# A change to a kernel

A Trainium2 kernel in Tile. Each change is traced through the code before it is run; then its result is given, and at the end why.

## The inputs

From the reference program:

~~~python
D_MODEL = 1024
BATCH = 1
SEQ = 1024
DEPTH = 1
ATT_HEADS = 8
ATT_KV_HEADS = 2
ATT_HEAD_DIM = 64
ATT_GROUP = ATT_HEADS // ATT_KV_HEADS
WINDOW = 128
ATT_BLOCK = 128
RET_HEADS = 4
RET_KEY_DIM = 128
RET_VAL_DIM = 256
RET_CHUNK = 128
D_FF = -(-8 * D_MODEL // (3 * 256)) * 256
EPS = 1e-6
ATT_Q_W = ATT_HEADS * ATT_HEAD_DIM
ATT_KV_W = ATT_KV_HEADS * ATT_HEAD_DIM
RET_QK_W = RET_HEADS * RET_KEY_DIM
RET_V_W = RET_HEADS * RET_VAL_DIM
IN_WIDTHS = (ATT_Q_W, ATT_KV_W, ATT_KV_W, RET_QK_W, RET_QK_W, RET_V_W, RET_V_W, D_MODEL, D_MODEL)
D_IN = sum(IN_WIDTHS)
HEAD_DIM = 64
D_MIX = D_MODEL
D_ATTN = D_MIX // 2
D_SGU = D_MIX - D_ATTN
N_ATTN_HEADS = D_ATTN // HEAD_DIM
N_SGU_GROUPS = D_SGU // HEAD_DIM
SGU_GROUP_DIM = D_SGU // N_SGU_GROUPS
D_IN_PROJ = 3 * D_ATTN + 2 * D_SGU
DILATED_BRANCHES = ((128, 1), (512, 4), (2048, 16))
SGU_CHUNK = 128
D_FF_2 = 4 * D_MODEL
N_REL_BUCKETS = 32
REL_MAX_DISTANCE = 1024
RMS_EPS = 1e-6
LN_EPS = 1e-5
NEG_INF = -1e30
def setup_inputs(seed=0):
    out = dict(first_inputs(seed))
    for name, value in second_inputs(seed + 1).items():
        if name != "x":
            out[name + "_2"] = value
    return out
def setup_inputs(seed=0):
    import zlib
    import numpy as np
    out = dict(_drawn_inputs(seed))
    spreads = {}
    factors = {'norm_mix': 2.763,
     'att_sinks': 28.688,
     'ret_gn_gain': 6.773,
     'norm_ffn': 3.451,
     'sgu_ln_b_2': 5.431}
    for name, (base, spread) in spreads.items():
        noise = np.random.default_rng([zlib.crc32(name.encode()), seed]).standard_normal(out[name].shape)
        drawn = base * np.exp(spread * noise) if base else spread * noise
        out[name] = __import__('jax').numpy.asarray(drawn.astype(out[name].dtype))
    for name, factor in factors.items():
        out[name] = (out[name] * factor).astype(out[name].dtype)
    return out
~~~

## The kernel

This version passes the check below. Parts that the changes do not touch are left out, as marked.

~~~python
from collections import deque
from contextlib import ExitStack
import numpy as np
import concourse.bass as bass
import concourse.tile as tile
from concourse import mybir
from concourse._compat import with_exitstack
F32 = mybir.dt.float32
F32R = mybir.dt.float32r
I32 = mybir.dt.int32
AF = mybir.ActivationFunctionType
ALU = mybir.AluOpType
PSUM = bass.MemoryType.PSUM
DRAM = bass.MemoryType.DRAM
P = 128
D = 1024
SEQ = 1024
NT = SEQ // P
DFF = 2816
DFF2 = 4096
EPS = 1e-6
LN_EPS = 1e-5
BIG = 3.0e38
O_AQ, O_AK, O_AV, O_RQ, O_RK, O_RV, O_RG, O_GA, O_GR = 0, 512, 640, 768, 1280, 1792, 2816, 3840, 4864
RET_LOG_G = np.log(1.0 - np.exp2(-5.0 - np.arange(4, dtype=np.float64)))
L_CLS = 512
L_BAND = 384
L_BIAS = L_CLS + L_BAND
# ... lines 29 to 48 left out
    def bucket(rel):
        n = np.abs(rel)
        nf = np.maximum(n, 1).astype(np.float32)
        large = 8 + (np.log(nf / np.float32(8)) / np.float32(np.log(128.0)) * np.float32(8)).astype(np.int32)
        large = np.minimum(large, 15)
        return np.where(rel > 0, 16, 0) + np.where(n < 8, n, large)
# ... lines 55 to 65 left out
            onehot[bucket(np.array(dl)), L_CLS + kk] = 1.0
            row[L_CLS + kk] = 0.0
    c["c_onehot"] = onehot
    c["c_row"] = row
    return c
class Act:
    def __init__(self, k, name, nkt):
        self.k, self.name, self.nkt = k, name, nkt
        self.t = {}
    def pair(self, kp, half):
        if (kp, half) not in self.t:
            self.t[(kp, half)] = (
                self.k.S(f"{self.name}h{kp}_{half}", [P, 2, 512], F32R),
                self.k.S(f"{self.name}l{kp}_{half}", [P, 2, 512], F32R),
            )
        return self.t[(kp, half)]
    def half(self, kt, half):
        h, l = self.t[(kt // 2, half)]
        return h[:, kt % 2, :], l[:, kt % 2, :]
    def tok(self, kt, t):
        h, l = self.t[(kt // 2, t // 4)]
        o = (t % 4) * P
        return h[:, kt % 2, o : o + P], l[:, kt % 2, o : o + P]
class Kern:
    NS = 44
    def __init__(self, ctx, tc, a):
        self.tc, self.nc, self.a = tc, tc.nc, a
        self.cp = ctx.enter_context(tc.tile_pool(name="cp", bufs=1))
        self.sp = ctx.enter_context(tc.tile_pool(name="sp", bufs=self.NS))
        self.rp = ctx.enter_context(tc.tile_pool(name="rp", bufs=2))
        self.hp = ctx.enter_context(tc.tile_pool(name="hp", bufs=5))
        self.mp = ctx.enter_context(tc.tile_pool(name="mp", bufs=24))
        self.pm = ctx.enter_context(tc.tile_pool(name="pm", bufs=5, space=PSUM))
        self.pt = ctx.enter_context(tc.tile_pool(name="pt", bufs=2, space=PSUM))
        self.pv = ctx.enter_context(tc.tile_pool(name="pv", bufs=1, space=PSUM))
        self.dp = ctx.enter_context(tc.tile_pool(name="dp", bufs=1, space=DRAM))
        self.n = 0
        self.pend, self.act = deque(), []
        self.chunks, self.pieces = [], []
        self.raw, self.raw_next, self.raw_live = {}, 0, 0
        self.n_split, self.n_used = 0, 0
        self.ready = {}
        self.ahead = 1
    def nm(self, s):
        self.n += 1
        return f"{s}_{self.n}"
    def S(self, name, shape=(P, 1024), dt=F32):
        return self.sp.tile(list(shape), dt, tag="s", name=self.nm(name))
    def H(self, name, shape=(P, 512), dt=F32):
        return self.hp.tile(list(shape), dt, tag="h", name=self.nm(name))
    def M(self, name, n):
        return self.mp.tile([P, 8], F32, tag="m", name=self.nm(name))[:, :n]
    def PM(self, name):
        return self.pm.tile([P, 512], F32, tag="mm", name=self.nm(name))
    def PS(self, name):
        return self.PM(name)
    def PT(self, name):
        return self.pt.tile([P, 4, P], F32, tag="tp", name=self.nm(name))
    def PV(self, name):
        return self.pv.tile([P, 512], F32, tag="pv", name=self.nm(name))
    def pump(self, new=1):
        for g in list(self.act):
            try:
                next(g)
            except StopIteration:
                self.act.remove(g)
        for _ in range(new):
            if not self.pend:
                break
            g = self.pend.popleft()
            try:
                next(g)
                self.act.append(g)
            except StopIteration:
                pass
    def drain(self, new=1):
        while self.pend or self.act:
            self.pump(new)
    def add_chunk(self, loads):
        self.chunks.append({"loads": loads, "left": 0})
        return len(self.chunks) - 1
    def add_piece(self, key, ck, shape, src):
        self.chunks[ck]["left"] += 1
        self.pieces.append((key, ck, shape, src))
    def load_raw(self, upto):
        while self.raw_next < len(self.chunks) and self.raw_next <= upto and self.raw_live < 2:
            ck = self.raw_next
            r = self.rp.tile([P, 2048], F32, tag="raw", name=self.nm("raw"))
            for dst, src in self.chunks[ck]["loads"]:
                self.nc.sync.dma_start(dst(r), src)
            self.raw[ck] = r
            self.raw_next += 1
            self.raw_live += 1
# ... lines 159 to 174 left out
    def tick(self):
        if self.n_split < len(self.pieces) and self.n_split - self.n_used < self.ahead:
            self.split_next()
    def get(self, key):
        while key not in self.ready:
            self.split_next()
        self.n_used += 1
        return self.ready.pop(key)
    def w_cols(self, w, kt0, nkt, c0, ncol):
        v = w[kt0 * P : (kt0 + nkt) * P, c0 : c0 + ncol].rearrange("(k p) c -> p k c", p=P)
        return (lambda r: r[:, : nkt * ncol].rearrange("p (k c) -> p k c", k=nkt)), v
    def t_chunk(self, w, c0, keys, kt0=0, nkt=8):
        ncol = P * len(keys)
        ck = self.add_chunk([self.w_cols(w, kt0, nkt, c0, ncol)])
        for u, key in enumerate(keys):
            def src(hi, lo, r, u=u):
                return hi, lo, r[:, : nkt * ncol].rearrange("p (k c) -> p k c", k=nkt)[:, :, u * P : (u + 1) * P]
            self.add_piece(key, ck, [P, nkt, P], src)
    def t2_chunk(self, wa, ca, wb, cb, keys):
        def load(s):
            return lambda r: r.rearrange("p (k s c) -> p k s c", k=8, s=2)[:, :, s, :]
        va = wa[:, ca : ca + P].rearrange("(k p) c -> p k c", p=P)
        vb = wb[:, cb : cb + P].rearrange("(k p) c -> p k c", p=P)
        ck = self.add_chunk([(load(0), va), (load(1), vb)])
        for u, key in enumerate(keys):
            def src(hi, lo, r, u=u):
                return hi, lo, r.rearrange("p (k s c) -> p k s c", k=8, s=2)[:, :, u, :]
            self.add_piece(key, ck, [P, 8, P], src)
    def m_chunk(self, w, kt0, nkt, c0, ncol, keys):
        ck = self.add_chunk([self.w_cols(w, kt0, nkt, c0, ncol)])
        n = nkt // len(keys)
        for u, key in enumerate(keys):
            def src(hi, lo, r, u=u):
                return hi, lo, r[:, : nkt * ncol].rearrange("p (k c) -> p k c", k=nkt)[:, u * n : (u + 1) * n, :]
            self.add_piece(key, ck, [P, n, ncol], src)
    def t_group(self, ps, w, X, half, kts, wk0=0, cs=0):
        nc = self.nc
        hi, lo = w
        n = len(kts)
        for i, kt in enumerate(kts):
            xh, xl = X.half(kt, half)
            wh, wl = hi[:, i + wk0, cs : cs + P], lo[:, i + wk0, cs : cs + P]
            nc.tensor.matmul(ps, wh, xh, start=(i == 0), stop=False)
            nc.tensor.matmul(ps, wh, xl, start=False, stop=False)
            nc.tensor.matmul(ps, wl, xh, start=False, stop=(i == n - 1))
    def t_unit(self, w, X, evac, kts=range(8)):
        for half in range(2):
            ps = self.PM("mm")
            self.t_group(ps, w, X, half, kts)
            self.tick()
            evac(half, ps)
            self.pump()
    def m_group(self, ps, X, t, ws):
        nc = self.nc
        n = len(ws)
        for i, (kt, wh, wl) in enumerate(ws):
            xh, xl = X.tok(kt, t)
            nc.tensor.matmul(ps, xh, wh, start=(i == 0), stop=False)
            nc.tensor.matmul(ps, xh, wl, start=False, stop=False)
            nc.tensor.matmul(ps, xl, wh, start=False, stop=(i == n - 1))
    def rstd(self, ssq, n, scale, eps):
        nc = self.nc
        v, s, r, u, w = (self.M(x, n) for x in ("rv", "rs", "rr", "ru", "rw"))
        ec = self.eps_col[eps]
        if n == 1:
            nc.scalar.activation(s, ssq, AF.Sqrt, bias=ec, scale=scale)
            nc.scalar.activation(v, ssq, AF.Identity, bias=ec, scale=scale)
            nc.vector.reciprocal(r, s)
            nc.scalar.activation(u, r, AF.Square)
            nc.scalar.activation(u, u, AF.Copy, scale=v)
            nc.scalar.activation(u, u, AF.Identity, bias=self.eps_col[1.5], scale=-0.5)
            nc.scalar.activation(w, u, AF.Copy, scale=r)
            return w
        nc.vector.tensor_scalar(v, ssq, scale, eps, op0=ALU.mult, op1=ALU.add)
        nc.scalar.activation(s, v, AF.Sqrt)
        nc.vector.reciprocal(r, s)
        nc.vector.tensor_tensor(u, r, r, ALU.mult)
        nc.vector.tensor_tensor(u, u, v, ALU.mult)
        nc.vector.tensor_scalar(u, u, -0.5, 1.5, op0=ALU.mult, op1=ALU.add)
        nc.vector.tensor_tensor(w, r, u, ALU.mult)
        return w
    def to_feat(self, xn, X, t):
        nc = self.nc
        o = (t % 4) * P
        for q in range(2):
            tp = self.PT("tp")
            for s in range(4):
                kt = 4 * q + s
                nc.tensor.transpose(tp[:, s, :], xn[:, kt * P : (kt + 1) * P], self.ident)
            for e in range(2):
                h, l = X.pair(2 * q + e, t // 4)
                nc.scalar.copy(h[:, :, o : o + P], tp[:, 2 * e : 2 * e + 2, :])
                nc.vector.tensor_tensor(
                    l[:, :, o : o + P], tp[:, 2 * e : 2 * e + 2, :], h[:, :, o : o + P].bitcast(F32), ALU.subtract)
    def norm_chain(self, xt, t, g_bc, X):
        nc = self.nc
        xn = self.S("xn")
        ssq = self.M("ssq", 1)
        nc.scalar.activation(xn, xt, AF.Square, accum_out=ssq)
        r = self.rstd(ssq, 1, 1.0 / D, EPS)
        nc.vector.scalar_tensor_tensor(xn, xt, r, g_bc, op0=ALU.mult, op1=ALU.mult)
        yield
        self.to_feat(xn, X, t)
    def bcast(self, name, ap, n=1024):
        t = self.S(name, [P, n])
        self.nc.sync.dma_start(t, ap.partition_broadcast(P))
        return t
    def plan(self):
        a = self.a
# ... lines 284 to 288 left out
            def load(s):
                return lambda r: r.rearrange("p (k s c) -> p k s c", k=8, s=2)[:, :, s, :]
            ck = self.add_chunk([(load(0), va), (load(1), vb)])
            for j in range(2):
                def src(hi, lo, r, j=j):
                    f = lambda t: t.rearrange("p k (s c) -> p k s c", s=2)
                    return f(hi), f(lo), r.rearrange("p (k s c) -> p k s c", k=8, s=2)[:, :, :, 64 * j : 64 * j + 64]
# ... lines 296 to 302 left out
        def ga_piece(i):
            if i // 2 not in ga_ck:
                ga_ck[i // 2] = self.add_chunk([self.w_cols(w_in, 0, 8, O_GA + 256 * (i // 2), 256)])
            def src(hi, lo, r, u=i % 2):
                return hi, lo, r.rearrange("p (k c) -> p k c", k=8)[:, :, u * P : (u + 1) * P]
            self.add_piece(f"ga{i}", ga_ck[i // 2], [P, 8, P], src)
        ao_ck = {}
        def ao_piece(i):
            c = i // 2
            if c not in ao_ck:
                loads = []
                for s in range(2):
                    v = wao[256 * s : 256 * s + 256, 512 * c : 512 * c + 512].rearrange("(k p) c -> p k c", p=64)
                    loads.append((lambda r, s=s: r[64 * s : 64 * s + 64].rearrange("p (k c) -> p k c", k=4), v))
                ao_ck[c] = self.add_chunk(loads)
            def src(hi, lo, r, u=i % 2):
                return hi, lo, r.rearrange("p (k c) -> p k c", k=4)[:, :, u * 256 : u * 256 + 256]
            self.add_piece(f"ao{i}", ao_ck[c], [P, 4, 256], src)
# ... lines 321 to 328 left out
        for half in range(2):
# ... lines 330 to 332 left out
                    def src(hi, lo, r, u=u):
                        return hi, lo, r.rearrange("p (k c) -> p k c", k=4)[:, :, u * 256 : u * 256 + 256]
                    self.add_piece(f"ro{half}_{2 * c + u}", ck, [P, 4, 256], src)
        def m_full(w, c0, key):
            for c in range(2):
                self.m_chunk(w, 4 * c, 4, c0, 512, [f"{key}_{2 * c}", f"{key}_{2 * c + 1}"])
# ... lines 339 to 360 left out
    def run(self):
        nc, a = self.nc, self.a
        self.plan()
        dp = self.dp
        self.ident = self.cp.tile([P, P], F32, name="ident")
        nc.sync.dma_start(self.ident, a["c_main"][:, 0:P])
        self.eps_col = {}
        for val in (EPS, LN_EPS, 1.5):
            self.eps_col[val] = self.cp.tile([P, 1], F32, name=self.nm("ec"))
            nc.vector.memset(self.eps_col[val], val)
        X = Act(self, "X", 8)
        xin = a["x"][0]
        g_mix = None
        for t in range(NT):
            xt = self.S("xt")
            nc.sync.dma_start(xt, xin[t * P : (t + 1) * P, :])
            if t == 0:
                g_mix = self.bcast("gmix", a["norm_mix"][0])
            self.pend.append(self.norm_chain(xt, t, g_mix, X))
            if t == 3:
                self.load_raw(10 ** 9)
            self.pump()
        dec = self.S("dec")
        nc.sync.dma_start(dec, a["c_main"][:, P : 9 * P])
        self.dect = [dec[:, P * h : P * (1 + h)] for h in range(4)]
        self.dq = [dec[:, P * (4 + h) : P * (5 + h)] for h in range(4)]
        self.dk = self.cp.tile([P, 4], F32, name="dk")
        nc.sync.dma_start(self.dk, a["c_main"][:, 9 * P :])
        self.drain()
        self.block1(X)
    def block1(self, X):
# ... lines 392 to 396 left out
        sink = self.cp.tile([P, 8], F32, name="sink")
        nc.sync.dma_start(sink, a["att_sinks"][0].partition_broadcast(P))
        nsink = self.cp.tile([P, 8], F32, name="nsink")
        nc.vector.tensor_scalar(nsink, sink, -1.0, None, op0=ALU.mult)
        self.sink, self.nsink = sink, nsink
        gnr = self.cp.tile([16, P], F32, name="gnr")
        nc.sync.dma_start(gnr[0:8, :], a["ret_gn_gain"][0].rearrange("(r c) -> r c", c=P))
        nc.sync.dma_start(gnr[8:16, :], a["sgu_b_2"][0])
        gcol = self.cp.tile([P, 16], F32, name="gcol")
# ... lines 406 to 414 left out
        def av_evac(h, ps):
            nc.scalar.copy(avt[:, 512 * h : 512 * h + 512], ps)
        def av_tr():
            for h in range(2):
                tp = self.PT("tp")
                for s in range(4):
                    t = 4 * h + s
                    nc.tensor.transpose(tp[:, s, :], avt[:, t * P : t * P + P], self.ident)
                nc.vector.tensor_copy(av[:, 512 * h : 512 * h + 512], tp.rearrange("p a b -> p (a b)"))
                yield
        self.t_unit(self.get("av"), X, av_evac)
        self.pend.append(av_tr())
        aq = []
        for t in range(4):
            q = self.S(f"aq{t}")
            aq.append(q)
            self.t_unit(self.get(f"aq{t}"), X, lambda h, ps: nc.vector.tensor_copy(q[:, 512 * h : 512 * h + 512], ps))
        self.drain()
        att = Act(self, "att", 4)
        for n in range(NT):
            for u in range(2):
                self.pend.append(self.att1_quad(n, u, aq, ak, av, att))
        gr_d = [dp.tile([P, 1024], F32, name=f"gr_d{i}") for i in range(8)]
        rg_d = [dp.tile([P, 1024], F32, name=f"rg_d{i}") for i in range(8)]
        for i in range(8):
            st = self.S("grs")
            self.t_unit(self.get(f"gr{i}"), X, lambda h, ps: nc.scalar.activation(
                st[:, 512 * h : 512 * h + 512], ps, AF.Tanh, scale=0.5))
            nc.sync.dma_start(gr_d[i], st)
        for i in range(8):
            st = self.S("rgs")
            def ev(h, ps):
                sl = st[:, 512 * h : 512 * h + 512]
                nc.scalar.activation(sl, ps, AF.Tanh, scale=0.5)
                nc.vector.scalar_tensor_tensor(sl, sl, 1.0, ps, op0=ALU.add, op1=ALU.mult)
            self.t_unit(self.get(f"rg{i}"), X, ev)
            nc.sync.dma_start(rg_d[i], st)
        self.drain()
        m_d = [dp.tile([P, 1024], F32, name=f"m_d{i}") for i in range(8)]
        ao = None
        for i in range(8):
            wga = self.get(f"ga{i}")
            if i % 2 == 0:
                ao = self.get(f"ao{i // 2}")
            st = self.S("m1")
            for half in range(2):
                pg = self.PM("ga")
                self.t_group(pg, wga, X, half, range(8))
                self.tick()
                tg = self.H("tg")
                nc.scalar.activation(tg, pg, AF.Tanh, scale=0.5)
                po = self.PM("ao")
                self.t_group(po, ao, att, half, range(4), cs=P * (i % 2))
                self.tick()
                nc.vector.scalar_tensor_tensor(st[:, 512 * half : 512 * half + 512], tg, 1.0, po, op0=ALU.add, op1=ALU.mult)
            nc.sync.dma_start(m_d[i], st)
        self.ret = Act(self, "ret", 8)
        for h in range(4):
            qd, kT = self.S("qd"), self.S("kT")
            v = [self.S("rv") for _ in range(2)]
            def q_ev(half, ps):
                nc.vector.tensor_tensor(
                    qd[:, 512 * half : 512 * half + 512].rearrange("p (c i) -> p c i", i=P),
                    ps.rearrange("p (c i) -> p c i", i=P),
                    self.dq[h][:, None, :].to_broadcast([P, 4, P]), ALU.mult)
# ... lines 480 to 483 left out
            for tt in range(4):
# ... lines 485 to 488 left out
                nc.scalar.copy(v[tt // 2][:, 512 * (tt % 2) : 512 * (tt % 2) + 512], ps)
                self.pump()
            self.drain()
            self.queue_retention(h, qd, kT, v, rg_d)
        MG = Act(self, "mg", 8)
        part = []
        for rnd in range(2):
            ro = None
            for i in range(8):
# ... lines 498 to 506 left out
                for half in range(2):
# ... lines 508 to 511 left out
                    g = self.H("g")
                    nc.vector.scalar_tensor_tensor(g, tr[:, sl], 1.0, ps, op0=ALU.add, op1=ALU.mult)
                    if rnd == 0:
                        nc.vector.tensor_tensor(m[:, sl], m[:, sl], g, ALU.add)
                    else:
                        nc.vector.tensor_tensor(g, m[:, sl], g, ALU.add)
                        hi, lo = MG.pair(i // 2, half)
                        nc.scalar.copy(hi[:, i % 2, :], g)
                        nc.vector.tensor_tensor(lo[:, i % 2, :], g, hi[:, i % 2, :].bitcast(F32), ALU.subtract)
                    self.pump()
            if rnd == 0:
                self.drain()
        res = []
        xin = a["x"][0]
        g_ffn = self.bcast("gffn", a["norm_ffn"][0])
        X2 = Act(self, "h1", 8)
        for ch in range(2):
            ws = [self.get(f"wo{ch}_{s}") for s in range(4)]
            wl = [(kt, ws[kt // 2][0][:, kt % 2, :], ws[kt // 2][1][:, kt % 2, :]) for kt in range(8)]
            for t in range(NT):
                if ch == 0:
                    xt = self.S("xt")
                    nc.sync.dma_start(xt, xin[t * P : (t + 1) * P, :])
                    res.append(xt)
                ps = self.PM("wo")
                self.m_group(ps, MG, t, wl)
                if ch == 0 or t >= 6:
                    self.tick()
                sl = res[t][:, 512 * ch : 512 * ch + 512]
                nc.vector.scalar_tensor_tensor(sl, ps, 0.5, sl, op0=ALU.mult, op1=ALU.add)
                if ch == 1:
                    self.pend.append(self.norm_chain(res[t], t, g_ffn, X2))
                self.pump()
        self.ffn1(X2, res)
    def ffn1(self, X, res):
        nc, a, dp = self.nc, self.a, self.dp
        x2_d = [dp.tile([P, 1024], F32, name=f"x2_d{t}") for t in range(NT)]
        Z = Act(self, "h2", 8)
        gf, gm = None, None
        self.ahead = 2
        for ci, (k0, n) in enumerate(self.ffn_chunks):
            last = ci == len(self.ffn_chunks) - 1
            mid = Act(self, "mid", n)
            for i in range(n):
                wg, wu = self.get(f"g{k0 + i}"), self.get(f"u{k0 + i}")
                for half in range(2):
                    if half == 1 and ci == 0 and i == 0:
                        self.drain()
                    pg = self.PM("g")
                    self.t_group(pg, wg, X, half, range(8))
                    self.tick()
                    sg = self.H("sg")
                    nc.scalar.activation(sg, pg, AF.Silu)
                    self.pump()
                    pu = self.PM("u")
                    self.t_group(pu, wu, X, half, range(8))
                    self.tick()
# ... lines 569 to 572 left out
                    nc.vector.tensor_tensor(lo[:, i % 2, :], f, hi[:, i % 2, :].bitcast(F32), ALU.subtract)
                    self.pump()
            if ci == 2:
                self.bias_build()
            if last:
                gf = self.bcast("gf", a["final_norm"])
                gm = self.bcast("gm", a["g_pre_mix_2"][0])
            for ch in range(2):
                ws = [self.get(f"d{k0}_{ch}_{s}") for s in range(n // 2)]
                wl = [(kt, ws[kt // 2][0][:, kt % 2, :], ws[kt // 2][1][:, kt % 2, :]) for kt in range(n)]
                for t in range(NT):
                    ps = self.PM("d")
                    self.m_group(ps, mid, t, wl)
                    self.tick()
                    sl = res[t][:, 512 * ch : 512 * ch + 512]
                    nc.vector.tensor_tensor(sl, ps, sl, ALU.add)
                    if last and ch == 1:
                        self.pend.append(self.final_chain(res[t], t, gf, gm, x2_d[t], Z))
                    self.pump()
        self.block2(Z, x2_d)
    def final_chain(self, xt, t, gf, gm, x2_d, Z):
        nc = self.nc
        xn = self.S("xn")
        ssq = self.M("ssq", 1)
        nc.scalar.activation(xn, xt, AF.Square, accum_out=ssq)
        r = self.rstd(ssq, 1, 1.0 / D, EPS)
        nc.vector.scalar_tensor_tensor(xt, xt, r, gf, op0=ALU.mult, op1=ALU.mult)
        nc.sync.dma_start(x2_d, xt)
        yield
        ssq = self.M("ssq", 1)
        nc.scalar.activation(xn, xt, AF.Square, accum_out=ssq)
        r = self.rstd(ssq, 1, 1.0 / D, EPS)
        nc.vector.scalar_tensor_tensor(xn, xt, r, gm, op0=ALU.mult, op1=ALU.mult)
        yield
        self.to_feat(xn, Z, t)
    def att1_quad(self, n, u, aq, ak, av, att):
        nc = self.nc
        nk = P if n == 0 else 2 * P
        nh = nk // P
        k0 = max(0, (n - 1) * P)
        c0 = 2 * P - nk
        sc = [self.PS("sc") for _ in range(2)]
        for j in range(2):
            for s in range(2):
                pr = slice(64 * s, 64 * s + 64)
                nc.tensor.matmul(sc[s][:, 256 * j : 256 * j + nk], aq[2 * u + j][pr, n * P : n * P + P],
                                 ak[pr, k0 : k0 + nk], start=True, stop=True)
        z = self.S("z", [P, 4, 256])
        nm, den, es = self.M("nm", 4), self.M("den", 4), self.M("es", 4)
        for s in range(2):
            for j in range(2):
                h, x = 4 * s + 2 * u + j, 2 * s + j
                nc.vector.tensor_tensor_reduce(
                    out=z[:, x, :nk], in0=sc[s][:, 256 * j : 256 * j + nk], in1=self.alibi[h][:, c0:], scale=-0.125,
                    scalar=self.nsink[:, h : h + 1], op0=ALU.add, op1=ALU.min, accum_out=nm[:, x : x + 1])
                nc.scalar.activation(z[:, x, :nk], z[:, x, :nk], AF.Exp, bias=nm[:, x : x + 1], scale=-1.0,
                                     accum_out=den[:, x : x + 1])
        sk = self.sink.rearrange("p (s r) -> p s r", s=2)[:, :, 2 * u : 2 * u + 2]
        nc.vector.tensor_tensor(es.rearrange("p (s r) -> p s r", s=2), nm.rearrange("p (s r) -> p s r", s=2), sk, ALU.add)
        nc.scalar.activation(es, es, AF.Exp)
        nc.vector.tensor_tensor(den, den, es, ALU.add)
        nc.vector.reciprocal(den, den)
        yield
        pT = self.S("pT", [P, 8, P])
        for s in range(2):
# ... lines 638 to 642 left out
            if s == 0:
                nc.scalar.copy(dst, tp[:, : 2 * nh, :])
            else:
                nc.vector.tensor_copy(dst, tp[:, : 2 * nh, :])
        yield
        pv = self.PV("pv")
        for s in range(2):
# ... lines 650 to 656 left out
        nc.vector.tensor_tensor(
            at.rearrange("p j s d -> p s j d"), pv[:, 0:256].rearrange("p (s j d) -> p s j d", s=2, j=2),
            den.rearrange("p (s j) -> p s j", s=2)[:, :, :, None].to_broadcast([P, 2, 2, 64]), ALU.mult)
        yield
        tp = self.PT("tp")
        for j in range(2):
# ... lines 663 to 667 left out
    def queue_retention(self, h, qd, kT, v, rg_d):
        nc = self.nc
        gc = float(np.exp(RET_LOG_G[h] * 128.0))
        st = {"S": None, "o": [None, None], "mv": None}
        g_dec = self.dect[h]
        def chunk(c):
            cs = slice(c * P, c * P + P)
            vc = v[c // 4][:, 256 * (c % 4) : 256 * (c % 4) + 256]
            tp = self.PT("tp")
            nc.tensor.matmul(tp[:, 0, :], kT[:, cs], qd[:, cs], start=True, stop=True)
            if c < 7:
                nc.tensor.transpose(tp[:, 1, :], kT[:, cs], self.ident)
            sd = self.H("sd", [P, 2, P])
            nc.vector.tensor_tensor(sd[:, 0, :], tp[:, 0, :], g_dec, ALU.mult)
            if c < 7:
                nc.vector.tensor_scalar(sd[:, 1, :], tp[:, 1, :], self.dk[:, h : h + 1], None, op0=ALU.mult)
            yield
            if c % 4 == 0:
                st["o"][c // 4] = self.S("ro", [P, 4, 256])
            if c == 0:
                st["mv"] = self.mp.tile([P, 8, 2], F32, tag="mv", name=self.nm("mv"), bufs=4)
            po = self.PS("po")[:, 0:256]
            nc.tensor.matmul(po, sd[:, 0, :], vc, start=True, stop=(c == 0))
            if c > 0:
                nc.tensor.matmul(po, qd[:, cs], st["S"], start=False, stop=True)
            if c < 7:
                kv = self.PV("kv")[:, 0:256]
                nc.tensor.matmul(kv, sd[:, 1, :], vc, start=True, stop=True)
                new = self.hp.tile([P, 256], F32, tag="st", name=self.nm("st"), bufs=2)
                if c == 0:
                    nc.vector.tensor_copy(new, kv)
                else:
                    nc.vector.scalar_tensor_tensor(new, st["S"], gc, kv, op0=ALU.mult, op1=ALU.add)
                st["S"] = new
            o = st["o"][c // 4][:, c % 4, :]
            nc.scalar.copy(o, po)
            bs = self.M("bs", 6)
            nc.vector.bn_stats(bs, o)
            nc.vector.bn_aggr(st["mv"][:, c, :], bs)
        def finish():
            r = self.rstd(st["mv"][:, :, 1], 8, 1.0, EPS)
            sg = [self.S("sgr") for _ in range(2)]
            for f in range(2):
                nc.sync.dma_start(sg[f], rg_d[2 * h + f])
            for c in range(8):
                o = st["o"][c // 4][:, c % 4, :]
                nc.vector.tensor_scalar(o, o, st["mv"][:, c, 0:1], r[:, c : c + 1], op0=ALU.subtract, op1=ALU.mult)
                if c % 4 == 3:
                    yield
            for half in range(2):
                for f in range(2):
                    tp = self.PT("tp")
                    for s in range(4):
                        nc.tensor.transpose(tp[:, s, :], st["o"][half][:, s, f * P : f * P + P], self.ident)
                    raw = self.H("rr")
                    nc.vector.scalar_tensor_tensor(
                        raw, tp.rearrange("p a b -> p (a b)"), self.gn2[:, 2 * h + f : 2 * h + f + 1],
                        sg[f][:, 512 * half : 512 * half + 512], op0=ALU.mult, op1=ALU.mult)
                    hi, lo = self.ret.pair(h, half)
                    nc.scalar.copy(hi[:, f, :], raw)
                    nc.vector.tensor_tensor(lo[:, f, :], raw, hi[:, f, :].bitcast(F32), ALU.subtract)
                    yield
        for c in range(8):
            self.pend.append(chunk(c))
        self.pend.append(finish())
    def bias_build(self):
        nc, a, dp = self.nc, self.a, self.dp
        rb = self.cp.tile([32, 8], F32, name="rb")
# ... lines 736 to 740 left out
        R = self.S("R", [8, L_BIAS])
        for lo, hi in ((0, L_CLS), (L_CLS, L_BIAS)):
            ps = self.PS("bias")
            nc.tensor.matmul(ps[0:8, : hi - lo], rb, oh[:, lo:hi], start=True, stop=True)
            nc.vector.scalar_tensor_tensor(R[:, lo:hi], ps[0:8, : hi - lo], 8.0, rw[:, lo:hi], op0=ALU.mult, op1=ALU.add)
        d1 = dp.tile([8, L_BIAS], F32, name="bias_d1")
        nc.sync.dma_start(d1, R)
        d2 = dp.tile([8, P, L_BIAS], F32, name="bias_d2")
        nc.sync.dma_start(d2, bass.AP(tensor=d1.tensor, offset=d1.offset, ap=[[L_BIAS, 8], [0, P], [1, L_BIAS]]))
        self.bias_d = d2
    def bias_load(self, off, n, name):
        d2 = self.bias_d
        per = 1024 // n
        tiles = []
        for h0 in range(0, 8, per):
            m = min(per, 8 - h0)
            t = self.S(name, [P, m, n])
            src = bass.AP(tensor=d2.tensor, offset=d2.offset + h0 * P * L_BIAS + off + 127,
                          ap=[[L_BIAS - 1, P], [P * L_BIAS, m], [1, n]])
            self.nc.sync.dma_start(t, src)
            tiles += [t[:, i, :] for i in range(m)]
        return tiles
    def block2(self, Z, x2_d):
        nc, a, dp = self.nc, self.a, self.dp
        self.ahead = 4
        v_d = dp.tile([SEQ, 512], F32, name="v_d")
        def pieces(key):
            ws = [self.get(f"{key}_{s}") for s in range(4)]
            return [(kt, ws[kt // 2][0][:, kt % 2, :], ws[kt // 2][1][:, kt % 2, :]) for kt in range(8)]
        wl = pieces("v")
        for t in range(NT):
            if t == 4:
                self.drain()
            ps = self.PM("v")
            self.m_group(ps, Z, t, wl)
            self.tick()
            vt = self.H("vt")
            nc.scalar.copy(vt, ps)
            nc.sync.dma_start(v_d[t * P : (t + 1) * P, :], vt)
            self.pump()
        zv = [self.S("zv", [P, 2, 512]) for _ in range(4)]
        zu = [self.S("zu", [P, 2, 512]) for _ in range(4)]
        mv = self.mp.tile([P, 8, 2], F32, tag="mv", name="lnmv", bufs=4)
        wl = pieces("zv")
        for t in range(NT):
            ps = self.PM("zv")
            self.m_group(ps, Z, t, wl)
# ... lines 788 to 791 left out
            nc.vector.bn_stats(bs, o)
            nc.vector.bn_aggr(mv[:, t, :], bs)
        wsr = self.S("wsr", [P, 8, P])
        nc.sync.dma_start(wsr, a["sgu_w_2"][0].rearrange("g t s -> t g s"))
# ... lines 796 to 799 left out
        wl = pieces("zu")
        for t in range(NT):
            ps = self.PM("zu")
            self.m_group(ps, Z, t, wl)
            self.tick()
            nc.scalar.activation(zu[t // 2][:, t % 2, :], ps, AF.Gelu_apprx_tanh)
        r = self.rstd(mv[:, :, 1], 8, 1.0, LN_EPS)
        wsT = self.S("wsT", [P, 8, P])
        for q in range(2):
# ... lines 809 to 812 left out
        MX = Act(self, "mx", 8)
        for t in range(NT):
            self.pend.append(self.sgu_tile(t, zv, zu, mv, r, lng, lnb, wsT, MX))
        qs, ks = [], []
        for i in range(4):
# ... lines 818 to 820 left out
        for i in range(4):
# ... lines 822 to 829 left out
            self.t_unit(self.get(f"k{i}"), Z, lambda h, ps: nc.scalar.copy(k[:, 512 * h : 512 * h + 512], ps))
        self.drain()
        cls_d = dp.tile([SEQ, 528], F32, name="cls_d")
        for c in range(4):
# ... lines 834 to 841 left out
        bb = self.bias_load(L_CLS, 256, "bb")
        self.drain()
        for n in range(NT):
            co = self.S("co", [P, 528])
            ca = self.S("ca", [P, 528])
            nc.sync.dma_start(ca, cls_d[n * P : n * P + P, :])
            for u in range(2):
                self.pend.append(self.dil_quad("b", n, u, qs, ks, vb, bb, co, None, ca, MX))
            self.pump()
            self.pump()
        self.drain()
        gpo = self.bcast("gpo", a["g_post_mix_2"][0])
        gpf = self.bcast("gpf", a["g_pre_ffn_2"][0])
        x3_d = [dp.tile([P, 1024], F32, name=f"x3_d{t}") for t in range(NT)]
        ys, xs = [], []
        sq = self.mp.tile([P, 8, 2], F32, tag="mv", name="msq", bufs=4)
        X3 = Act(self, "h3", 8)
        self.ahead = 2
        for ch in range(2):
            wl = pieces(f"wp{ch}")
            for t in range(NT):
                if ch == 0:
                    ys.append(self.S("y"))
                else:
                    xt = self.S("x2")
                    nc.sync.dma_start(xt, x2_d[t])
                    xs.append(xt)
# ... lines 869 to 875 left out
                nc.scalar.activation(junk, sl, AF.Square, accum_out=sq[:, t, ch : ch + 1])
                if ch == 1:
                    self.pend.append(self.post_chain(ys[t], xs[t], t, sq, gpo, gpf, x3_d[t], X3))
                self.pump()
        self.ffn2(X3, x3_d)
    def post_chain(self, y, xt, t, sq, gpo, gpf, x3_d, X3):
        nc = self.nc
        ssq = self.M("ssq", 1)
        nc.vector.tensor_tensor(ssq, sq[:, t, 0:1], sq[:, t, 1:2], ALU.add)
        r = self.rstd(ssq, 1, 1.0 / D, EPS)
        nc.vector.scalar_tensor_tensor(y, y, r, gpo, op0=ALU.mult, op1=ALU.mult)
        nc.vector.tensor_tensor(xt, xt, y, ALU.add)
        nc.sync.dma_start(x3_d, xt)
        yield
        ssq = self.M("ssq", 1)
        nc.scalar.activation(y, xt, AF.Square, accum_out=ssq)
        r = self.rstd(ssq, 1, 1.0 / D, EPS)
        nc.vector.scalar_tensor_tensor(y, xt, r, gpf, op0=ALU.mult, op1=ALU.mult)
        yield
        self.to_feat(y, X3, t)
    def ffn2(self, X, x3_d):
        nc, a = self.nc, self.a
        ys, xs = [], {}
        gpo = None
        self.ahead = 2
        for c in range(8):
            mid = Act(self, "mid2", 4)
            for i in range(4):
                w = self.get(f"f{4 * c + i}")
                for half in range(2):
                    if half == 1 and c == 0 and i == 0:
                        self.drain()
                    ps = self.PM("f")
                    self.t_group(ps, w, X, half, range(8))
                    self.tick()
                    rl = self.H("rl")
                    nc.scalar.activation(rl, ps, AF.Relu)
                    f = self.H("f")
                    nc.vector.tensor_tensor(f, rl, rl, ALU.mult)
                    hi, lo = mid.pair(i // 2, half)
                    nc.scalar.copy(hi[:, i % 2, :], f)
                    nc.vector.tensor_tensor(lo[:, i % 2, :], f, hi[:, i % 2, :].bitcast(F32), ALU.subtract)
                    self.pump()
            if c == 7:
                gpo = self.bcast("gpo2", a["g_post_ffn_2"][0])
            for ch in range(2):
                ws = [self.get(f"e{c}_{ch}_{s}") for s in range(2)]
                wl = [(kt, ws[kt // 2][0][:, kt % 2, :], ws[kt // 2][1][:, kt % 2, :]) for kt in range(4)]
                for t in range(NT):
                    if c == 0 and ch == 0:
                        ys.append(self.S("y2"))
                    if c == 7 and ch == 1:
                        xs[t] = self.S("x3")
                        nc.sync.dma_start(xs[t], x3_d[t])
# ... lines 930 to 933 left out
                    if c == 0:
                        nc.vector.tensor_copy(sl, ps)
                    else:
                        nc.vector.tensor_tensor(sl, ps, sl, ALU.add)
                    if c == 7 and ch == 1:
                        self.pend.append(self.out_chain(ys[t], xs[t], t, gpo))
                    self.pump()
        self.drain()
    def out_chain(self, y, xt, t, gpo):
        nc = self.nc
        junk = self.S("junk")
        ssq = self.M("ssq", 1)
        nc.scalar.activation(junk, y, AF.Square, accum_out=ssq)
        r = self.rstd(ssq, 1, 1.0 / D, EPS)
        nc.vector.scalar_tensor_tensor(y, y, r, gpo, op0=ALU.mult, op1=ALU.mult)
        nc.vector.tensor_tensor(y, y, xt, ALU.add)
        nc.sync.dma_start(self.a["out"][0][t * P : (t + 1) * P, :], y)
        yield
    def sgu_tile(self, t, zv, zu, mv, r, lng, lnb, wsT, MX):
        nc = self.nc
        z, g = zv[t // 2][:, t % 2, :], zu[t // 2][:, t % 2, :]
        nc.vector.tensor_scalar(z, z, mv[:, t, 0:1], r[:, t : t + 1], op0=ALU.subtract, op1=ALU.mult)
        nc.vector.tensor_tensor(z, z, lng, ALU.mult)
        nc.vector.tensor_tensor(z, z, lnb, ALU.add)
        yield
        ps = self.PS("sgu")
        for q in range(8):
            nc.tensor.matmul(ps[:, 64 * q : 64 * q + 64], wsT[:, q, :], z[:, 64 * q : 64 * q + 64], start=True, stop=True)
        m = self.H("mx", [P, 8, 64])
        nc.vector.tensor_tensor(m, ps.rearrange("p (g c) -> p g c", g=8),
                                self.sgub[:, :, None].to_broadcast([P, 8, 64]), ALU.add)
        m2 = m.rearrange("p g c -> p (g c)")
        nc.vector.tensor_tensor(m2, m2, g, ALU.mult)
        yield
        self.tr4(m2, MX, 2, t)
    def tr4(self, m2, MX, kp0, t):
        nc = self.nc
        tp = self.PT("tp")
        for s in range(4):
            nc.tensor.transpose(tp[:, s, :], m2[:, s * P : s * P + P], self.ident)
        o = (t % 4) * P
        for e in range(2):
            hi, lo = MX.pair(kp0 + e, t // 4)
            nc.scalar.copy(hi[:, :, o : o + P], tp[:, 2 * e : 2 * e + 2, :])
            nc.vector.tensor_tensor(
                lo[:, :, o : o + P], tp[:, 2 * e : 2 * e + 2, :], hi[:, :, o : o + P].bitcast(F32), ALU.subtract)
    def dil_quad(self, kind, where, u, qs, ks, vt, bias, co, cls_d, ca=None, MX=None):
        nc = self.nc
        if kind == "c":
            c, qb = where
            q0, k0, step, nk, b0 = c + 512 * qb, c, 4, 256, 128 - 128 * qb
            segs = [(0, P, vt[c][:, 0, :]), (P, P, vt[c][:, 1, :])]
        else:
            n = where
            lo, hi = max(0, P * n - 64), min(SEQ, P * n + 192)
# ... lines 989 to 994 left out
        for j in range(2):
            for s in range(2):
                pr = slice(64 * s, 64 * s + 64)
                nc.tensor.matmul(
                    sc[s][:, 256 * j : 256 * j + nk], qs[2 * u + j][pr, q0 : q0 + step * (P - 1) + 1 : step],
                    ks[2 * u + j][pr, k0 : k0 + step * (nk - 1) + 1 : step], start=True, stop=True)
        z = self.S("z", [P, 4, 256])
        for s in range(2):
            for j in range(2):
                h, x = 4 * u + 2 * j + s, 2 * j + s
                nmc = co[:, 520 + h : 521 + h]
                nc.vector.tensor_tensor_reduce(
                    out=z[:, x, :nk], in0=sc[s][:, 256 * j : 256 * j + nk], in1=bias[h][:, b0 : b0 + nk], scale=-0.125,
                    scalar=BIG, op0=ALU.add, op1=ALU.min, accum_out=nmc)
                nc.scalar.activation(z[:, x, :nk], z[:, x, :nk], AF.Exp, bias=nmc, scale=-1.0,
                                     accum_out=co[:, 512 + h : 513 + h])
        yield
        pT = self.S("pT", [P, 8, P])
        for g in range(2):
# ... lines 1014 to 1017 left out
            if kind == "c" or segs[0][1] == segs[1][1]:
                if g == 0:
                    nc.scalar.copy(pT[:, 0:4, :], tp)
                else:
                    nc.vector.tensor_copy(pT[:, 4:8, :], tp)
            else:
                for e, (o, w, _) in enumerate(segs):
                    src = tp.rearrange("p (x e) q -> p x e q", e=2)[0:w, :, e, :]
                    dst = pT[:, 4 * g : 4 * g + 4, :].rearrange("p (x e) q -> p x e q", e=2)[0:w, :, e, :]
                    if g == 0:
                        nc.scalar.copy(dst, src)
                    else:
                        nc.vector.tensor_copy(dst, src)
        yield
        pv = self.PV("pv")
        for x in range(4):
# ... lines 1034 to 1043 left out
        if u == 0:
            return
        yield
        t = where
        d = self.mp.tile([P, 2, 8], F32, tag="d2", name=self.nm("d2"), bufs=4)
        e = self.mp.tile([P, 2, 8], F32, tag="d2", name=self.nm("d2"), bufs=4)
# ... lines 1050 to 1055 left out
        nc.vector.tensor_tensor(d[:, 1, :], e[:, 1, :], co[:, 512:520], ALU.mult)
        nc.vector.tensor_tensor(rc, d[:, 0, :], d[:, 1, :], ALU.add)
        nc.vector.reciprocal(rc, rc)
        nc.vector.tensor_tensor(e, e, rc[:, None, :].to_broadcast([P, 2, 8]), ALU.mult)
        for s, src in enumerate((ca, co)):
            v3 = src[:, 0:512].rearrange("p (h d) -> p h d", h=8)
            nc.vector.tensor_tensor(v3, v3, e[:, s, :, None].to_broadcast([P, 8, 64]), ALU.mult)
        nc.vector.tensor_tensor(co[:, 0:512], co[:, 0:512], ca[:, 0:512], ALU.add)
        yield
        self.tr4(co[:, 0:512], MX, 0, t)
@with_exitstack
def kernel_body(ctx: ExitStack, tc: tile.TileContext, args: dict):
    with tc.manual_schedule():
        Kern(ctx, tc, args).run()
_INS = ['x', 'norm_mix', 'w_in', 'att_sinks', 'ret_gn_gain', 'w_att_o', 'w_ret_o', 'w_out', 'norm_ffn', 'w_gate',
        'w_up', 'w_down', 'final_norm', 'g_pre_mix_2', 'w_in_2', 'sgu_ln_g_2', 'sgu_ln_b_2', 'sgu_w_2', 'sgu_b_2',
        'w_out_2', 'g_post_mix_2', 'g_pre_ffn_2', 'w_ff1_2', 'w_ff2_2', 'g_post_ffn_2', 'rel_bias_2']
_OUT = (1, 1024, 1024)
def kernel(**inputs):
# ... lines 1075 to 1078 left out
    data = {name: np.ascontiguousarray(inputs[name]) for name in _INS}
    data.update(_constants())
    for name, arr in data.items():
        arrays[f"in_{name}_dram"] = arr
        args[name] = nc.dram_tensor(f"in_{name}_dram", arr.shape, mybir.dt.from_np(arr.dtype), kind="ExternalInput").ap()
    args["out"] = nc.dram_tensor("out_0_dram", _OUT, F32, kind="ExternalOutput").ap()
# ... lines 1085 to 1089 left out
~~~

## The check

Each version is built for the chip and then run in the instruction-level simulator with its race detector on. The run must end, and the outputs must be finite and agree with the reference within bounds. A version can fail by a data race, a semaphore race, a deadlock, NaN or inf, wrong values, a read of memory that it has not written, or a refusal by the build. The simulator fills memory that was never written with NaN and refuses most reads of bytes that still belong to an earlier tile. Tile gives a tile its slot at its first write; tiles of one tag take their slots in the order in which the code first writes them, while other ready work may be reordered; a deadlock over slots is found when the kernel is built.

## Change 1, to the kernel above

~~~diff
--- before.py
+++ after.py
@@ -72,6 +72,12 @@
     def __init__(self, k, name, nkt):
         self.k, self.name, self.nkt = k, name, nkt
         self.t = {}
+        self.missing = set()
+    def expect(self, tiles):
+        self.missing |= set(tiles)
+    def ensure(self, tiles):
+        while self.missing & set(tiles):
+            self.k.pump()
     def pair(self, kp, half):
         if (kp, half) not in self.t:
             self.t[(kp, half)] = (
@@ -80,9 +86,11 @@
             )
         return self.t[(kp, half)]
     def half(self, kt, half):
+        self.ensure(range(4 * half, 4 * half + 4))
         h, l = self.t[(kt // 2, half)]
         return h[:, kt % 2, :], l[:, kt % 2, :]
     def tok(self, kt, t):
+        self.ensure([t])
         h, l = self.t[(kt // 2, t // 4)]
         o = (t % 4) * P
         return h[:, kt % 2, o : o + P], l[:, kt % 2, o : o + P]
@@ -233,27 +241,36 @@
             nc.tensor.matmul(ps, xh, wl, start=False, stop=False)
             nc.tensor.matmul(ps, xl, wh, start=False, stop=(i == n - 1))
     def rstd(self, ssq, n, scale, eps):
+        g = self.rstd_steps(ssq, n, scale, eps)
+        while True:
+            try:
+                next(g)
+            except StopIteration as e:
+                return e.value
+    def rstd_steps(self, ssq, n, scale, eps):
         nc = self.nc
         v, s, r, u, w = (self.M(x, n) for x in ("rv", "rs", "rr", "ru", "rw"))
         ec = self.eps_col[eps]
+        nc.scalar.activation(s, ssq, AF.Sqrt, bias=ec, scale=scale)
+        nc.scalar.activation(v, ssq, AF.Identity, bias=ec, scale=scale)
+        yield
+        nc.vector.reciprocal(r, s)
         if n == 1:
-            nc.scalar.activation(s, ssq, AF.Sqrt, bias=ec, scale=scale)
-            nc.scalar.activation(v, ssq, AF.Identity, bias=ec, scale=scale)
-            nc.vector.reciprocal(r, s)
             nc.scalar.activation(u, r, AF.Square)
             nc.scalar.activation(u, u, AF.Copy, scale=v)
             nc.scalar.activation(u, u, AF.Identity, bias=self.eps_col[1.5], scale=-0.5)
             nc.scalar.activation(w, u, AF.Copy, scale=r)
-            return w
-        nc.vector.tensor_scalar(v, ssq, scale, eps, op0=ALU.mult, op1=ALU.add)
-        nc.scalar.activation(s, v, AF.Sqrt)
-        nc.vector.reciprocal(r, s)
-        nc.vector.tensor_tensor(u, r, r, ALU.mult)
-        nc.vector.tensor_tensor(u, u, v, ALU.mult)
-        nc.vector.tensor_scalar(u, u, -0.5, 1.5, op0=ALU.mult, op1=ALU.add)
-        nc.vector.tensor_tensor(w, r, u, ALU.mult)
+        else:
+            nc.vector.tensor_tensor(u, r, r, ALU.mult)
+            nc.vector.tensor_tensor(u, u, v, ALU.mult)
+            nc.vector.tensor_scalar(u, u, -0.5, 1.5, op0=ALU.mult, op1=ALU.add)
+            nc.vector.tensor_tensor(w, r, u, ALU.mult)
+        yield
         return w
     def to_feat(self, xn, X, t):
+        X.missing.discard(t)
+        self._to_feat(xn, X, t)
+    def _to_feat(self, xn, X, t):
         nc = self.nc
         o = (t % 4) * P
         for q in range(2):
@@ -271,7 +288,7 @@
         xn = self.S("xn")
         ssq = self.M("ssq", 1)
         nc.scalar.activation(xn, xt, AF.Square, accum_out=ssq)
-        r = self.rstd(ssq, 1, 1.0 / D, EPS)
+        r = yield from self.rstd_steps(ssq, 1, 1.0 / D, EPS)
         nc.vector.scalar_tensor_tensor(xn, xt, r, g_bc, op0=ALU.mult, op1=ALU.mult)
         yield
         self.to_feat(xn, X, t)
@@ -369,6 +386,7 @@
             self.eps_col[val] = self.cp.tile([P, 1], F32, name=self.nm("ec"))
             nc.vector.memset(self.eps_col[val], val)
         X = Act(self, "X", 8)
+        X.expect(range(NT))
         xin = a["x"][0]
         g_mix = None
         for t in range(NT):
@@ -525,6 +543,7 @@
         xin = a["x"][0]
         g_ffn = self.bcast("gffn", a["norm_ffn"][0])
         X2 = Act(self, "h1", 8)
+        X2.expect(range(NT))
         for ch in range(2):
             ws = [self.get(f"wo{ch}_{s}") for s in range(4)]
             wl = [(kt, ws[kt // 2][0][:, kt % 2, :], ws[kt // 2][1][:, kt % 2, :]) for kt in range(8)]
@@ -547,6 +566,7 @@
         nc, a, dp = self.nc, self.a, self.dp
         x2_d = [dp.tile([P, 1024], F32, name=f"x2_d{t}") for t in range(NT)]
         Z = Act(self, "h2", 8)
+        Z.expect(range(NT))
         gf, gm = None, None
         self.ahead = 2
         for ci, (k0, n) in enumerate(self.ffn_chunks):
@@ -555,8 +575,6 @@
             for i in range(n):
                 wg, wu = self.get(f"g{k0 + i}"), self.get(f"u{k0 + i}")
                 for half in range(2):
-                    if half == 1 and ci == 0 and i == 0:
-                        self.drain()
                     pg = self.PM("g")
                     self.t_group(pg, wg, X, half, range(8))
                     self.tick()
@@ -595,13 +613,13 @@
         xn = self.S("xn")
         ssq = self.M("ssq", 1)
         nc.scalar.activation(xn, xt, AF.Square, accum_out=ssq)
-        r = self.rstd(ssq, 1, 1.0 / D, EPS)
+        r = yield from self.rstd_steps(ssq, 1, 1.0 / D, EPS)
         nc.vector.scalar_tensor_tensor(xt, xt, r, gf, op0=ALU.mult, op1=ALU.mult)
         nc.sync.dma_start(x2_d, xt)
         yield
         ssq = self.M("ssq", 1)
         nc.scalar.activation(xn, xt, AF.Square, accum_out=ssq)
-        r = self.rstd(ssq, 1, 1.0 / D, EPS)
+        r = yield from self.rstd_steps(ssq, 1, 1.0 / D, EPS)
         nc.vector.scalar_tensor_tensor(xn, xt, r, gm, op0=ALU.mult, op1=ALU.mult)
         yield
         self.to_feat(xn, Z, t)
@@ -705,7 +723,7 @@
             nc.vector.bn_stats(bs, o)
             nc.vector.bn_aggr(st["mv"][:, c, :], bs)
         def finish():
-            r = self.rstd(st["mv"][:, :, 1], 8, 1.0, EPS)
+            r = yield from self.rstd_steps(st["mv"][:, :, 1], 8, 1.0, EPS)
             sg = [self.S("sgr") for _ in range(2)]
             for f in range(2):
                 nc.sync.dma_start(sg[f], rg_d[2 * h + f])
@@ -769,8 +787,6 @@
             return [(kt, ws[kt // 2][0][:, kt % 2, :], ws[kt // 2][1][:, kt % 2, :]) for kt in range(8)]
         wl = pieces("v")
         for t in range(NT):
-            if t == 4:
-                self.drain()
             ps = self.PM("v")
             self.m_group(ps, Z, t, wl)
             self.tick()
@@ -856,6 +872,7 @@
         ys, xs = [], []
         sq = self.mp.tile([P, 8, 2], F32, tag="mv", name="msq", bufs=4)
         X3 = Act(self, "h3", 8)
+        X3.expect(range(NT))
         self.ahead = 2
         for ch in range(2):
             wl = pieces(f"wp{ch}")
@@ -882,14 +899,14 @@
         nc = self.nc
         ssq = self.M("ssq", 1)
         nc.vector.tensor_tensor(ssq, sq[:, t, 0:1], sq[:, t, 1:2], ALU.add)
-        r = self.rstd(ssq, 1, 1.0 / D, EPS)
+        r = yield from self.rstd_steps(ssq, 1, 1.0 / D, EPS)
         nc.vector.scalar_tensor_tensor(y, y, r, gpo, op0=ALU.mult, op1=ALU.mult)
         nc.vector.tensor_tensor(xt, xt, y, ALU.add)
         nc.sync.dma_start(x3_d, xt)
         yield
         ssq = self.M("ssq", 1)
         nc.scalar.activation(y, xt, AF.Square, accum_out=ssq)
-        r = self.rstd(ssq, 1, 1.0 / D, EPS)
+        r = yield from self.rstd_steps(ssq, 1, 1.0 / D, EPS)
         nc.vector.scalar_tensor_tensor(y, xt, r, gpf, op0=ALU.mult, op1=ALU.mult)
         yield
         self.to_feat(y, X3, t)
@@ -903,8 +920,6 @@
             for i in range(4):
                 w = self.get(f"f{4 * c + i}")
                 for half in range(2):
-                    if half == 1 and c == 0 and i == 0:
-                        self.drain()
                     ps = self.PM("f")
                     self.t_group(ps, w, X, half, range(8))
                     self.tick()
@@ -944,11 +959,10 @@
         junk = self.S("junk")
         ssq = self.M("ssq", 1)
         nc.scalar.activation(junk, y, AF.Square, accum_out=ssq)
-        r = self.rstd(ssq, 1, 1.0 / D, EPS)
+        r = yield from self.rstd_steps(ssq, 1, 1.0 / D, EPS)
         nc.vector.scalar_tensor_tensor(y, y, r, gpo, op0=ALU.mult, op1=ALU.mult)
         nc.vector.tensor_tensor(y, y, xt, ALU.add)
         nc.sync.dma_start(self.a["out"][0][t * P : (t + 1) * P, :], y)
-        yield
     def sgu_tile(self, t, zv, zu, mv, r, lng, lnb, wsT, MX):
         nc = self.nc
         z, g = zv[t // 2][:, t % 2, :], zu[t // 2][:, t % 2, :]
~~~

### Trace

1. Diff, in order.
- `Act`: new set `missing`, with `expect` and `ensure`; `half` asks for tokens 4·half..4·half+3, `tok` for `[t]`; `ensure` calls `self.k.pump()`.
- `rstd` becomes a wrapper over the generator `rstd_steps`, which has two yields. The n=8 branch now takes `s` and `v` from ScalarE with `bias=ec`. Tag "m".
- `to_feat` discards `t`, then calls `_to_feat`.
- `norm_chain`, `final_chain`, `finish`, `post_chain`, `out_chain` use `yield from`; `out_chain` loses its last `yield`.
- `expect(range(NT))` on X, X2, Z, X3.
- Three `drain()` calls are removed: ffn1, block2 at t=4, ffn2.

Left out and not guessed at: `split_next`, the `ffn_chunks` definition in plan, and parts of block1 and block2, so exact slot totals for tag "s" cannot all be formed.

2. Can `ensure` spin for ever in Python, or re-enter a running generator? It spins only if a missing token has no chain in `pend` or `act`. X: eight chains are appended and `self.drain()` runs before `block1`. X2: eight appended in the ch==1 loop, before `ffn1`. Z: eight in the last chunk's ch==1 loop, before `block2`. X3: eight before `ffn2`. Each pump advances every active chain and starts one. Re-entry would need a generator that calls `half` or `tok`; the printed generators use `pair`, `to_feat` and raw tiles only. The callers are `t_group` and `m_group`, run from the main line. Closed.

3. Could the pump land inside an accumulation group? `X.half(kt, half)` at i=0 runs `ensure` before the first `start=True` matmul, and clears all four tokens of the half; at i=1..7 the set is already empty. `ps = self.PM(...)` is created earlier but has no slot until its first write. The chains use `PT`, another tag. The PSUM group stays whole.

4. Is a token discarded before its bytes exist? `X.missing.discard(t)` precedes `_to_feat`, but the same Python call issues every transpose, copy and subtract for token t before `ensure` can test again. The matmuls follow in program order, and Tile adds the waits. `pair` has then filled `self.t`, so no KeyError arises either. Closed.

5. X2 by hand. `norm_chain` now has four steps. Chain t starts at pump t, does to_feat at pump t+3. After pump 7, chains 0..4 are done. ffn1 half 0 needs 0..3: present. Its two pumps finish 5 and 6. Half 1 asks for 4..7; one pump finishes 7. Thus the removed drain is covered.

6. Z by hand. `final_chain` has seven steps (0: square and sqrt; 2: scale `xt` and DMA; 5: scale `xn`; 6: to_feat). Chain t ends at pump t+6. After pump 7, chains 0 and 1 are done; block2's v loop pumps once per t, so chain 2 ends after t=0, chain 3 after t=1, chain 7 after t=5. At every `tok` the token is there, and `ensure` is a backstop. `x2_d` is stored at step 2, well before `dma_start(xt, x2_d[t])`.

7. X3 by hand. Seven steps as well. At ffn2, chains 0 and 1 are done; half 0 pumps twice to reach chain 3 (pump 9); half 0 then pumps once, and half 1 pumps up to 13. `x3_d` is stored at step 2; the read is in c==7. Closed.

8. Does the longer life of `xn`, `xs` and `ys` overfill the 44 "s" slots? Peaks, in code order:
- wo, ch=1: before pump 3, at t=2: res 8, MG 16, weights 8, g_ffn 1, xn 3 = 36. The X2 half 0 tiles (8) are now first written at pump 3, after MG's half 0 was last read at t=3. The old order wrote them at t=1 with MG at 16: 8+16+8+1+1+8 = 42. The new order is easier there.
- End of ffn1, pump 7: res 5, xn 6, gf and gm 2, Z 8, plus v weights 8 and up to 8 ahead = 37. At pump 10: res 2, xn 4, gm 1, Z 16, 16 weights = 39. This takes weight pieces as two slots each, which `split_next` would confirm.
- post_chain, t=6: ys 8, xs 6, MX half 8, weights 8, gains 2, X3 8 = 40, with at most 4 ahead. The old peak at t=2 was 8+2+16+8+2+8 = 44.

No total passes 44, and each waiting tile's predecessors are read by earlier instructions. The margin at post_chain is thin and rests on hidden lines, so some deadlock doubt remains.

9. Tag "m", 24 slots. A chain holds `ssq`, `s`, `v` across one yield, then `w` across the next. Its tiles take slots at first write, so about three after step 0 and one after step 1. Of seven staggered chains, two are at first-yield stages and two at second ones, so under a dozen are live, with the five of one running `rstd`. `finish` adds `w` for two more steps. Fits.

10. n=8 path of `rstd_steps`. `nc.scalar.activation(s, ssq, AF.Sqrt, bias=ec, scale=scale)` with `ssq` = `mv[:, :, 1]`, a stepped [P,8] SBUF view, and `ec` a [P,1] column memset in `run` for EPS and LN_EPS. The Trainium skill gives ACTIVATE as func(scale·in+bias) with a per-partition pointer bias, so the operand is legal and the value is the same. The Newton step follows on VectorE, unchanged. The wrapper returns `e.value`, which is `w`.

11. `finish`: does `mv` exist when it starts? In a pump, active generators go first: chunk 7's second step writes `mv[:, 7, :]`, then `finish` starts. Its two extra steps fall before the end of `self.drain()` (next head, or the rnd==0 end), so `self.ret` is filled before its rnd 1 readers. Whether rnd 0 touches head 3's `ret` is in left-out lines; `finish` there ends at a different pump, but the drain at the end of rnd 0 is unchanged.

12. `out_chain`: `yield from` keeps it a generator; the final `self.drain()` finishes all stores. `junk` is written only in step 0, so it frees at once.

13. Weighing. No data, value or legality fault appears. The riskiest new access is the read of X2, Z and X3 without a drain; `while self.missing & set(tiles): self.k.pump()` closes it. What remains is slot pressure from longer chains, found within 44. The forecast is that the version passes.

Verdict before the run: it passes the check (chance of passing: 86 in 100).

### Result

The version passed the check.

## Why change 1 passed

A near version read memory that it had not written, or went out of bounds:

~~~text
RuntimeError: Attempt to read data for sbuf tensor h3h0_0_2362_14950 (id: 1537) accessed memory that's potentially conflicting with
  - mxl0_0_2103_13659 (line 113, id: 1359)
~~~

From that version to this one:

~~~diff
--- before.py
+++ after.py
@@ -73,4 +73,10 @@
         self.k, self.name, self.nkt = k, name, nkt
         self.t = {}
+        self.missing = set()
+    def expect(self, tiles):
+        self.missing |= set(tiles)
+    def ensure(self, tiles):
+        while self.missing & set(tiles):
+            self.k.pump()
     def pair(self, kp, half):
         if (kp, half) not in self.t:
@@ -81,7 +87,9 @@
         return self.t[(kp, half)]
     def half(self, kt, half):
+        self.ensure(range(4 * half, 4 * half + 4))
         h, l = self.t[(kt // 2, half)]
         return h[:, kt % 2, :], l[:, kt % 2, :]
     def tok(self, kt, t):
+        self.ensure([t])
         h, l = self.t[(kt // 2, t // 4)]
         o = (t % 4) * P
@@ -261,4 +269,7 @@
         return w
     def to_feat(self, xn, X, t):
+        X.missing.discard(t)
+        self._to_feat(xn, X, t)
+    def _to_feat(self, xn, X, t):
         nc = self.nc
         o = (t % 4) * P
@@ -376,4 +387,5 @@
             nc.vector.memset(self.eps_col[val], val)
         X = Act(self, "X", 8)
+        X.expect(range(NT))
         xin = a["x"][0]
         g_mix = None
@@ -532,4 +544,5 @@
         g_ffn = self.bcast("gffn", a["norm_ffn"][0])
         X2 = Act(self, "h1", 8)
+        X2.expect(range(NT))
         for ch in range(2):
             ws = [self.get(f"wo{ch}_{s}") for s in range(4)]
@@ -554,4 +567,5 @@
         x2_d = [dp.tile([P, 1024], F32, name=f"x2_d{t}") for t in range(NT)]
         Z = Act(self, "h2", 8)
+        Z.expect(range(NT))
         gf, gm = None, None
         self.ahead = 2
@@ -562,6 +576,4 @@
                 wg, wu = self.get(f"g{k0 + i}"), self.get(f"u{k0 + i}")
                 for half in range(2):
-                    if half == 1 and ci == 0 and i == 0:
-                        self.drain()
                     pg = self.PM("g")
                     self.t_group(pg, wg, X, half, range(8))
@@ -776,6 +788,4 @@
         wl = pieces("v")
         for t in range(NT):
-            if t == 4:
-                self.drain()
             ps = self.PM("v")
             self.m_group(ps, Z, t, wl)
@@ -863,4 +873,5 @@
         sq = self.mp.tile([P, 8, 2], F32, tag="mv", name="msq", bufs=4)
         X3 = Act(self, "h3", 8)
+        X3.expect(range(NT))
         self.ahead = 2
         for ch in range(2):
@@ -910,6 +921,4 @@
                 w = self.get(f"f{4 * c + i}")
                 for half in range(2):
-                    if half == 1 and c == 0 and i == 0:
-                        self.drain()
                     ps = self.PM("f")
                     self.t_group(ps, w, X, half, range(8))
~~~

The riskiest place is `ffn2`'s first group, which reads `X.half(kt, 0)`, that is tokens 0..3 of X3. With `yield from self.rstd_steps`, `post_chain` takes seven steps, so chain t reaches `to_feat` at pump t+6. The eight pumps of the `ch == 1` loop finish only chains 0 and 1.

The near version already splits the chains, but its only guard here is `if half == 1 and c == 0 and i == 0: self.drain()`. That comes after half 0's matmuls have been issued, so tokens 2 and 3 of half 0 are still unwritten. The message fits: `h3h0_0` (X3, pair 0, half 0) is read while its slot still conflicts with `mxl0_0`, an earlier MX tile. That the conflicting bytes are those of tokens 2 and 3 is likely; the message does not say.

This version adds `X3.expect(range(NT))`, and `half` calls `self.ensure(range(4 * half, 4 * half + 4))`. Two extra pumps issue chains 2 and 3 before the first matmul, and three more before half 1 cover tokens 5..7.

The original kernel was protected by its three-step `post_chain`, which had finished chains 0..5 by then. The deciding rule, that most reads of bytes still belonging to an earlier tile are refused, comes from the stated check and the message; the pump counts come from the code.

On a chip. No chip run of this version is shown, and a pass in the simulator leaves that open.

The trace in hindsight. The forecast was right, and step 7 decides it: after the loop "chains 0 and 1 are done", and `ensure` supplies the rest before each half is read.

Step 3 is false in "at i=1..7 the set is already empty": during `ffn2`'s half 0, `missing` still holds 4..7; its intersection with 0..3 is empty.

Step 8 is false in "At pump 10: res 2, xn 4 ... = 39": after pump 10 chains 0..4 are finished, so xn is 3, the weights are 14 and the sum 36. At chain 4's first write of Z half 1 it is res 3, xn 4, hence at most 38. Both stay within 44.

Step 9 is false in "A chain holds `ssq`, `s`, `v` across one yield": both reads of `ssq` in `rstd_steps` come before that yield, so only `s` and `v` cross it. The count for tag "m" is lower than the trace says, and its conclusion stands.

Step 8's weight counts rested on the left-out `split_next`. The pass settles its open doubt about a slot deadlock.

To carry over. When a generator chain gains yields, recount how many pumps finish the token each reader needs, including readers that run before the existing drain; here half 0 depended on pump counts alone until `ensure` was added.
